# A change to a kernel

A Trainium2 kernel in raw Bass. Each change is traced through the code before it is run; then its result is given, and at the end why.

## The inputs

From the reference program:

~~~python
D_MODEL = 1024
BATCH = 1
SEQ = 256
DEPTH = 1
DEC_BATCH = 8
DEC_SEQ = 1
PAST_LEN = 1024
PAGE_SIZE = 128
H_A = 8
DH_A = 64
Q_BLOCK = 128
FORGET_BIAS = 7.0
H_B = 4
DK_B = 64
DV_B = 128
GLA_RANK = 16
GLA_TAU = 16.0
GLA_CHUNK = 64
N_EXPERTS = 32
TOP_K = 4
D_FF = 1024
SWIGLU_LIMIT = 7.0
SWIGLU_ALPHA = 1.702
MOE_BLOCK = 128
RMS_EPS = 1e-6
W_A = H_A * DH_A
WK_B = H_B * DK_B
WV_B = H_B * DV_B
IN_SIZES = (W_A, W_A, W_A, H_A, WK_B, WK_B, WV_B, WV_B, GLA_RANK, D_MODEL, D_MODEL)
D_IN = sum(IN_SIZES)
kernel_name = "fox_gla_parallel_moe_adaln_step"
_drawn_inputs = setup_inputs
def setup_inputs(seed: int = 0) -> dict:
    key = jax.random.key(seed)
    ks = jax.random.split(key, 40)
    n_pages = PAST_LEN // PAGE_SIZE
    n_phys = (DEC_BATCH * n_pages * 5) // 4
    f32 = jnp.float32
    def nrm(k, shape, scale):
        return jax.random.normal(k, shape, f32) * scale
    L = DEPTH
    d = D_MODEL
    inputs = {
        "x_prompt": nrm(ks[0], (BATCH, SEQ, d), 1.0),
        "x_sample": nrm(ks[1], (DEC_BATCH, DEC_SEQ, d), 1.0),
        "c_prompt": nrm(ks[2], (BATCH, d), 1.0),
        "c_sample": nrm(ks[3], (DEC_BATCH, d), 1.0),
        "cache_k": nrm(ks[4], (L, n_phys, PAGE_SIZE, H_A, DH_A), 1.0),
        "cache_v": nrm(ks[5], (L, n_phys, PAGE_SIZE, H_A, DH_A), 1.0),
        "cache_logf": jax.nn.log_sigmoid(FORGET_BIAS + nrm(ks[6], (L, n_phys, PAGE_SIZE, H_A), 1.0)),
        "state_gla": nrm(ks[7], (L, DEC_BATCH, H_B, DK_B, DV_B), 0.5),
        "page_table": jax.random.permutation(ks[8], n_phys)[:DEC_BATCH * n_pages]
                          .reshape(DEC_BATCH, n_pages).astype(jnp.int32),
        "g_mix": 1.0 + nrm(ks[9], (L, d), 0.01),
        "g_ffn": 1.0 + nrm(ks[10], (L, d), 0.01),
        "g_final": 1.0 + nrm(ks[11], (d,), 0.01),
        "w_ada": nrm(ks[12], (L, d, 6 * d), 0.5 * d ** -0.5),
        "b_ada": nrm(ks[13], (L, 6 * d), 0.01),
        "w_in": nrm(ks[14], (L, d, D_IN), d ** -0.5),
        "b_f": FORGET_BIAS + nrm(ks[15], (L, H_A), 0.5),
        "w_alpha": nrm(ks[16], (L, GLA_RANK, WK_B), GLA_RANK ** -0.5),
        "b_alpha": nrm(ks[17], (L, WK_B), 0.5),
        "g_gla": 1.0 + nrm(ks[18], (L, WV_B), 0.01),
        "w_branch": nrm(ks[19], (L, W_A + WV_B, d), W_A ** -0.5),
        "w_o": nrm(ks[20], (L, d, d), d ** -0.5),
        "w_router": nrm(ks[21], (L, d, N_EXPERTS), d ** -0.5),
        "b_router": nrm(ks[22], (L, N_EXPERTS), 0.01),
        "w_gu": nrm(ks[23], (L, N_EXPERTS, d, 2 * D_FF), d ** -0.5),
        "b_gu": nrm(ks[24], (L, N_EXPERTS, 2 * D_FF), 0.01),
        "w_d": nrm(ks[25], (L, N_EXPERTS, D_FF, d), D_FF ** -0.5),
        "b_d": nrm(ks[26], (L, N_EXPERTS, d), 0.01),
    }
    return inputs
def setup_inputs(seed=0):
    import zlib
    import numpy as np
    out = dict(_drawn_inputs(seed))
    spreads = {}
    factors = {'cache_k': 6.706,
     'cache_v': 5.467,
     'cache_logf': 200.0,
     'g_mix': 3.969,
     'g_ffn': 13.88,
     'g_final': 187.055,
     'g_gla': 30.05,
     'b_router': 24.821,
     'b_gu': 100.561,
     'b_d': 200.0}
    for name, (base, spread) in spreads.items():
        noise = np.random.default_rng([zlib.crc32(name.encode()), seed]).standard_normal(out[name].shape)
        drawn = base * np.exp(spread * noise) if base else spread * noise
        out[name] = __import__('jax').numpy.asarray(drawn.astype(out[name].dtype))
    for name, factor in factors.items():
        out[name] = (out[name] * factor).astype(out[name].dtype)
    return out
~~~

## The kernel

This version passes the check below. Parts that the changes do not touch are left out, as marked.

~~~python
from contextlib import ExitStack
import concourse.bass as bass
import numpy as np
from concourse import mybir
F32 = mybir.dt.float32
I32 = mybir.dt.int32
U32 = mybir.dt.uint32
ALU = mybir.AluOpType
ACT = mybir.ActivationFunctionType
AX_X = mybir.AxisListType.X
P = 128
D = 1024
KT = D // P
TP = 256
# ... lines 15 to 22 left out
NE, TOPK, FF = 32, 4, 1024
CAP = 64
PCAP = CAP - NS
QUADS = NE // 4
BIAS_QUAD = 3
PAIRS = NE // 2
MAX_ROUNDS = -(-TP // PCAP)
EPS = 1e-6
LIMIT, ALPHA = 7.0, 1.702
# ... lines 32 to 44 left out
WIN = {"qa": (QA, 512), "ka": (KA, 512), "va": (VA, 512), "fqk": (QB, 512), "vb": (VB, 512),
       "rb": (RB, 512), "ga0": (GA, 512), "ga1": (GA + 512, 512), "gb0": (GB, 512), "gb1": (GB + 512, 512)}
SLOTS = 6
PLACES = 8
SLOT = 512 * KT
H2_BANKS = (0, 1, 7, 5)
LAST = ["gb1", "ada11", "wb0", "wb1", "wo0", "wo1"]
EXPERT_SLOTS = [SLOT_OF[item] for item in LAST[0:4]] + [7] + [SLOT_OF[item] for item in LAST[4:6]] + [6]
# ... lines 53 to 59 left out
def decoder_step(nc, x_prompt, x_sample, c_prompt, c_sample, cache_k, cache_v, cache_logf, state_gla,
# ... lines 61 to 64 left out
    with ExitStack() as ctx:
# ... lines 66 to 69 left out
        ps = ctx.enter_context(nc.psum_tensor("ps", [P, 8, 512], F32))
# ... lines 71 to 76 left out
        before = sb("before", [P, P])
        after = sb("after", [P, P])
# ... lines 79 to 85 left out
        modT = sb("modT", [P, 48, 9])
        gain1 = sb("gain1", [P, KT, 9])
        gain2 = sb("gain2", [P, KT, 9])
        xT = sb("xT", [P, KT, T])
# ... lines 90 to 108 left out
        ALLP = slice(0, P)
# ... lines 110 to 115 left out
        places = [ring[:, n, :] for n in range(SLOTS)] + [early[:, 2 * D:2 * D + SLOT], zone[:, 8656:8656 + SLOT]]
# ... lines 117 to 141 left out
        attn_flat = attn[:, :, :].rearrange("p a b -> p (a b)")
# ... lines 143 to 162 left out
        acc = part(zone, ALLP, 0, KT, T)
        xg = part(zone, ALLP, 2112, KT, 4, CAP)
        gate_hid = part(zone, ALLP, 4160, 2 * FF)
        gate_v = part(zone, ALLP, 4160, FF)
        hid = part(zone, ALLP, 5184, FF)
        b_gu_rows = part(zone, ALLP, 6208, 512)
        pick = part(zone, ALLP, 6720, 2, 4, PCAP)
        put = part(zone, ALLP, 7168, 3, 4, CAP)
        putT = part(zone, ALLP, 7936, 2, T)
        place = part(zone, ALLP, 8464, 3, NE)
        gates = part(zone, ALLP, 8560, 3, NE)
        w_r = part(attn_flat, ALLP, 0, KT, NE)
        b_d_sb = k_flat[0:NE, 0:D]
        gatesT = k_flat[0:NE, D:D + T]
        logitsT = gatesT
# ... lines 178 to 183 stand in the diff
                 7: [[(zone, 0, 2 * FF)], [(oT_flat, 0, FF), (spare_1024, FF, FF)]]}
        def spare_columns(i, j, c):
            for home, c0, width in spare[i][j]:
                if c0 <= c * 512 < c0 + width:
                    return home[:, c * 512 - c0:(c + 1) * 512 - c0]
        expert_row = dec_scores[:, :, :].rearrange("p a b -> p (a b)")[:, 0:4 * CAP].rearrange("p (e c) -> p e c", c=CAP)
        at = [0]
        def tiny(rows, *dims):
# ... lines 192 to 194 left out
            return part(small, slice(0, rows), off, *dims)
# ... lines 196 to 233 left out
        g_row = tok[:, 2, :]
# ... lines 235 to 237 left out
        eps_col = tiny(P, 1)
        eps_root = tiny(P, 1)
        landed = [sem(f"landed{s}") for s in range(PLACES)]
# ... lines 241 to 250 left out
        def sig(name):
            if name not in named:
                named[name] = sem("s_" + name)
            return named[name]
# ... lines 255 to 268 left out
        def arrived(eng, item):
            eng.wait_ge(landed[landing[item][0]], landing[item][1])
        def gate_up_done(n, first):
            return n * 12 + (8 if first else 4) - SPARES
        def down_done(n, last):
            return n * 12 + (12 if last else 20) - SPARES
        def expert_load(kind, i, q, par, edge):
            at_ = 12 * par + ((i if edge else i - 4) if kind == "gu" else (8 + i if edge else 16 + i))
            at_ -= 0 if kind == "gu" and edge and isinstance(q, int) and q + par == 0 else SPARES
            slot = EXPERT_SLOTS[at_ % PLACES]
            return q * 24 + at_, slot, (q * 3 + (at_ // PLACES + 1)) * 16 + slot_count[slot]
# ... lines 280 to 286 left out
        def load_pages(eng, item, half, done, slot_free):
            slot = landing[item][0]
# ... lines 289 to 298 left out
        def _(pe):
# ... lines 300 to 415 left out
            def tiles(item, first, name, numbers, free=True):
                for i in numbers:
                    project(item, WIN[item][0] + first + i * P, P, f"{name}{i}",
                            last=(first + (i + 1) * P == WIN[item][1]), free=free)
# ... lines 420 to 460 left out
            for k in range(KT):
                pe.matmul(bank[0:HA, 0:T], w_f[:, k, :], hT[:, k, :], start=(k == 0), stop=(k == KT - 1),
                          skip_group_check=True)
                ins = pe.matmul(bank[32:48, 0:T], w_alr[:, k, :], hT[:, k, :], start=(k == 0), stop=(k == KT - 1),
                                skip_group_check=True)
# ... lines 466 to 533 left out
            def pair_scores(i):
                banks = [vector_bank(), vector_bank(ahead=1)]
                last = [None, None]
# ... lines 537 to 638 left out
            for i in range(2):
                banks, last = [vector_bank(), vector_bank(ahead=1)], [None, None]
# ... lines 641 to 648 left out
            banks, last = [scalar_bank(), scalar_bank(ahead=1)], [None, None]
# ... lines 650 to 661 left out
            for i in range(2):
                banks, last = [vector_bank(), vector_bank(ahead=1)], [None, None]
# ... lines 664 to 803 left out
            def gate_bias(par, banks):
                for c in banks:
                    for j in range(2):
                        rows = slice(NE * c, NE * c + NE)
                        pe.matmul(ps[64 * j:64 * j + CAP, c, :], expert_row[rows, 2 * par + j, :],
                                  b_gu_rows[rows, :], start=True, stop=False,
                                  skip_group_check=True)
# ... lines 811 to 818 left out
            pe.matmul(bank[:, NE:2 * NE], before[:, :], chosen[:, 1, :], start=False, stop=True)\
                .then_inc(routed("places")[0], 1)
# ... lines 821 to 825 left out
            def output_bias(q):
                pe.wait_ge(sig("b_d"), 16)
                pe.wait_ge(sig("gates"), 1)
                pe.wait_ge(sig("read"), q * 10 + 3)
# ... lines 830 to 833 left out
                for m in range(KT):
                    if m >= 2:
                        pe.wait_ge(sig("bias_taken"), m)
                    elif m == 1:
                        pe.wait_ge(sig("read"), q * 10 + 4)
                    pe.matmul(ps[:, 6 + m % 2, 0:T], b_d_sb[:, feature_columns(m)], gatesT,
                              start=True, stop=True).then_inc(sig("bias_filled"), 1)
            def gather(q, cold):
                pe.wait_ge(sig("pick_ready"), q + 1)
                for i in range(KT // 2):
                    if i >= 2:
                        pe.wait_ge(sig("read"), q * 10 + (i - 1))
                    elif not cold:
                        pe.wait_ge(sig("read"), q * 10 + (i - 1))
# ... lines 848 to 855 left out
            def gather_half(par):
                if par == 0:
                    pe.wait_ge(sig("pick_ready"), 1)
                for i in range(2):
                    if par:
                        pe.wait_ge(sig("read"), 1 + i)
# ... lines 862 to 869 left out
            def expert_slot(kind, i, q, par, edge):
                _, slot, value = expert_load(kind, i, q, par, edge)
                pe.wait_ge(landed[slot], value)
                return places[slot]
            def gate_up(q, par, edge, cold, half_by_half=False, between=None, by_tile=False):
                n = q * 2 + par
                if not cold:
                    if par == 0:
                        pe.wait_ge(sig("rows_ready"), q + 1)
                    pe.wait_ge(sig("up_clipped"), n)
                    gate_bias(par, range(4))
                for k in range(KT):
                    in_spare = cold and edge and k >= KT - SPARES
                    if cold and edge and k == KT - SPARES:
                        pe.wait_ge(sig("spares_landed"), 16 * sum(len(h) for i in range(KT - SPARES, KT) for h in spare[i]))
                    if by_tile and not in_spare:
                        w = expert_slot("gu", k, q, par, edge)[:, 0:2 * 2 * FF].rearrange("p (j c) -> p j c", j=2)
                    elif k % 2 == 0 and not in_spare:
                        w_two = [expert_slot("gu", k + j, q, par, edge)[:, 0:2 * 2 * FF].rearrange("p (k c) -> p k c", k=2)
                                 for j in range(2)]
                    if k % 2 == 0 and (cold or (par == 1 and half_by_half)):
                        pe.wait_ge(sig("read"), 1 + k // 4 + 2 * par)
                    elif k % 2 == 0 and par == 0:
                        pe.wait_ge(sig("read"), q * 10 + (k // 2 + 1))
                    for c in range(4):
                        for j in range(2):
                            cols = slice(c * 512, (c + 1) * 512)
                            rows = spare_columns(k, j, c) if in_spare else w[:, j, cols] if by_tile else w_two[j][:, k % 2, cols]
                            ins = pe.matmul(ps[64 * j:64 * j + CAP, c, :], xg[:, k, 2 * par + j, :], rows,
                                            start=False, stop=(k == KT - 1), skip_group_check=True)
                            if not by_tile and k % 2 == 1 and c == 3:
                                ins.then_inc(sig("slots_used"), 1)
                    if by_tile:
                        ins.then_inc(sig("spares_used" if in_spare else "slots_used"), 1)
                    if between is not None and k % 2 == 1:
                        between(k // 2)
# ... lines 906 to 915 stand in the diff
                ins.then_inc(sig("filled"), 1)
            def turn_hidden(q, par, first, last_rnd=None, after_bias=False):
                pe.wait_ge(sig("hid_ready"), q * 2 + (par + 1))
                for g in range(2):
                    if last_rnd is not None:
                        pe.wait_ge(sig("half_added"), last_rnd * 2 * KT + (7 + g))
                    if par == 0 or first:
                        pe.wait_ge(sig("read"), q * 10 + (3 + 2 * par + g))
# ... lines 924 to 927 left out
                    for k in range(4):
                        ins = transpose(ps[:, 6 + g, k * P:(k + 1) * P], hid[:, hidden_columns(4 * g + k)])
                    ins.then_inc(sig("filled"), 1)
            def turn_put(q, last=False):
                pe.wait_ge(sig("put_ready"), q + 1)
                for par in range(2):
                    if last:
                        pe.wait_ge(sig("added"), q * KT + (par - 1 + KT))
                    else:
                        pe.wait_ge(sig("read"), q * 10 + (7 + par))
                    for t, (t0, tn) in enumerate(TOK_TILES):
# ... lines 939 to 961 stand in the diff
                                            w[j][:, kk, c * 512:(c + 1) * 512],
# ... lines 963 to 972 stand in the diff
                                    start=True, stop=True)
                ins.then_inc(sig("g_filled"), 1)
            def early_half(rnd, q):
                pe.wait_ge(sig("ye_ready"), (q - 1) * 2 + 1)
                for m in range(KT):
                    if m >= 2:
                        pe.wait_ge(sig("half_added"), rnd * 2 * KT + (m - 1))
                    else:
                        pe.wait_ge(sig("read"), q * 10 + (3 + m))
                    pe.matmul(ps[:, 6 + m % 2, 0:T], ye_tok[0][:, feature_columns(m)], putT[:, 0, :],
                              start=True, stop=True).then_inc(sig("half_summed"), 1)
            def half_products(rnd, q, blocks):
                for m in blocks:
                    if m >= 2:
# ... lines 987 to 995 stand in the diff
                return pe.matmul(ps[:, m, 0:T], ye_tok[1][:, feature_columns(m)], putT[:, 1, :], start=True, stop=True)
            def final_turns(rnd, q, t):
                for m in range(KT):
                    if t == 0 and m == 0:
                        pe.wait_ge(sig("samples_half"), rnd + 1)
# ... lines 1001 to 1003 left out
                    ins = transpose(ps[:, 2 * t + m // 4, feature_columns(m % 4)], xT[:, m, t * P:(t + 1) * P])
                ins.then_inc(sig("x2_turned"), 1)
            def final_sample_turns(rnd):
                pe.wait_ge(sig("x2_samples"), rnd + 1)
                for m in range(KT):
                    ins = transpose(ps[0:NS, 4 + m // 4, feature_columns(m % 4)], xT[:, m, TP:T])
                ins.then_inc(sig("x2_turned"), 1)
            def last_quad(rnd, q):
# ... lines 1012 to 1036 stand in the diff
                final_sample_turns(rnd)
            def combine(q, pars=(0, 1)):
                pe.wait_ge(sig("ye_ready"), q * 2 + 2)
                pe.wait_ge(sig("read"), q * 10 + 10)
                for m in range(KT):
                    if m >= 2:
                        pe.wait_ge(sig("added"), q * KT + (KT + m - 1))
                    else:
                        pe.wait_ge(sig("read"), q * 10 + (15 + m))
# ... lines 1046 to 1049 left out
            def quad(q, first, cold, bias=False):
                if bias:
                    output_bias(q)
                gate_up(q, 0, first, cold, by_tile=first)
                if first:
                    if cold:
                        gather_half(1)
# ... lines 1057 to 1067 stand in the diff
            def one_round(rnd):
                q = rnd * QUADS
                cold = isinstance(rnd, int)
                if not cold:
                    pe.wait_ge(sig("added"), q * KT + KT)
                    pe.wait_ge(sig("x2_samples"), rnd)
                    pe.wait_ge(sig("y_ready"), rnd * 3)
                if cold:
# ... lines 1076 to 1078 left out
                quad(q, True, cold)
                with pe.Fori(1, BIAS_QUAD) as i:
                    quad(q + i, False, False)
                quad(q + BIAS_QUAD, False, False, bias=cold)
                with pe.Fori(BIAS_QUAD + 1, QUADS - 1) as i:
# ... lines 1084 to 1093 left out
        def _(act):
# ... lines 1095 to 1114 left out
            def copy_out(dst, name, rows=P, cols=T, func=ACT.Copy, scale=1.0):
# ... lines 1116 to 1119 left out
                nc.scalar.activation(dst, src, func, scale=scale).then_inc(scalar_free, 1)
# ... lines 1121 to 1136 left out
            def take_rows(n, bank_no):
# ... lines 1138 to 1140 left out
                nc.scalar.activation(mod_rows, ps[:, bank_no, :], ACT.Copy).then_inc(sig(f"mod{n}_rows"), 1)
            def take_half_rows(half):
                act.wait_ge(sig("mod0_full"), half + 1)
                nc.scalar.activation(mod_rows[:, half * 256:half * 256 + 256], ps[:, 5, half * 256:half * 256 + 256],
                                     ACT.Copy).then_inc(sig("mod0_rows"), 1)
            take_half_rows(0)
            act.wait_ge(sig("gain1"), 1)
            for k in range(1, KT, 2):
                nc.scalar.activation(hT[:, k, 0:TP], hT[:, k, 0:TP], ACT.Copy,
                                     scale=gain1[:, k, 0:1]).then_inc(sig("h_odd"), 1)
# ... lines 1151 to 1237 left out
            for off in (6336, 1056):
                late = part(zone, ALLP, off, 2 * T)
# ... lines 1240 to 1249 left out
            for f in range(2):
                other = slice(64 - 64 * f, 128 - 64 * f)
                nc.scalar.activation(kd_tok[other, :, :, :].rearrange("p i c k -> p (i c k)"), take(f"kd_tok{f}")[other, :],
                                     ACT.Copy).then_inc(scalar_free, 1)
# ... lines 1254 to 1259 left out
            def squares(x_ready, sq_ready):
                for k in range(KT):
                    act.wait_ge(sig(x_ready), k + 1)
                    nc.scalar.activation(sq_zone[:, k % 4, :], xT[:, k, :], ACT.Square).then_inc(sig(sq_ready), 1)
# ... lines 1264 to 1267 left out
            for n in range(4):
                t, g = n // 2, n % 2
                act.wait_ge(sig("h2_full"), n + 1)
                nc.scalar.activation(tok[:, t, g * 512:(g + 1) * 512], ps[:, H2_BANKS[n], :], ACT.Copy,
                                     scale=x1_inv[:, t:t + 1]).then_inc(sig("h2_tok"), 1)
            act.wait_ge(*routed("top_shift"))
            nc.scalar.activation(logits, logits, ACT.Exp).then_inc(sig("top_exp"), 1)
            def take_gathered(q):
                for i in range(KT // 2):
                    act.wait_ge(sig("filled"), q * 10 + (i + 1))
                    for kk in range(2):
                        k = 2 * i + kk
                        ins = nc.scalar.activation(
                            xg[:, k, :, 0:PCAP],
                            ps[:, 6 + i % 2, kk * 4 * PCAP:(kk + 1) * 4 * PCAP].rearrange("p (e s) -> p e s", s=PCAP),
                            ACT.Identity, bias=modT[:, 24 + k, 0:1], scale=gain2[:, k, 0:1])
                    ins.then_inc(sig("read"), 1)
            def take_half(par):
                for i in range(2):
                    act.wait_ge(sig("filled"), 2 * par + i + 1)
                    for kk in range(4):
                        k = 4 * i + kk
                        ins = nc.scalar.activation(
                            xg[:, k, 2 * par:2 * par + 2, 0:PCAP],
                            ps[:, 6 + i, kk * 2 * PCAP:(kk + 1) * 2 * PCAP].rearrange("p (e s) -> p e s", s=PCAP),
                            ACT.Identity, bias=modT[:, 24 + k, 0:1], scale=gain2[:, k, 0:1])
                    ins.then_inc(sig("read"), 1)
            def sigmoid(q, par):
                act.wait_ge(sig("gate_ready"), q * 2 + (par + 1))
# ... lines 1297 to 1303 stand in the diff
                    act.wait_ge(sig("filled"), q * 10 + (5 + 2 * par + g))
                    nc.scalar.activation(hidT[:, 4 * g:4 * g + 4, :].rearrange("p a b -> p (a b)"), ps[:, 6 + g, :],
                                         ACT.Copy).then_inc(sig("read"), 1)
            def take_put(q, last=False):
                for par in range(2):
                    act.wait_ge(sig("filled"), q * 10 + ((7 if last else 9) + par))
                    nc.scalar.activation(putT[:, par, :], ps[:, 6 + par, 0:T], ACT.Copy).then_inc(sig("read"), 1)
            def take_output(q, par, last=False):
                act.wait_ge(sig("slots_used"), down_done(q * 2 + par, last))
                for c in range(2):
                    ins = nc.scalar.activation(ye_tok[par][:, c * 512:(c + 1) * 512], ps[:, 4 + c, :], ACT.Copy)
                ins.then_inc(sig("ye_ready"), 1)
            def finish(rnd, q):
                nc.scalar.activation(eps_root, eps_col, ACT.Sqrt)
                act.wait_ge(sig("down_half"), rnd + 1)
                nc.scalar.activation(ye_tok[1][:, 0:512], ps[:, 4, :], ACT.Copy).then_inc(sig("ye_half"), 1)
                act.wait_ge(sig("slots_used"), down_done(q * 2 + 1, True))
                nc.scalar.activation(ye_tok[1][:, 512:1024], ps[:, 5, :], ACT.Copy).then_inc(sig("ye_ready"), 1)
                for t in range(3):
# ... lines 1323 to 1325 left out
                                         ACT.Square, accum_out=x2_ss[0:rows, t:t + 1]).then_inc(sig("x2_sq"), 1)
                    act.wait_ge(sig("x2_sq"), rnd * 3 + (t + 1))
                    nc.scalar.activation(x2_inv[0:rows, t:t + 1], x2_ss[0:rows, t:t + 1], ACT.Sqrt,
                                         bias=eps_col[0:rows, 0:1], scale=1.0 / D).then_inc(sig("x2_roots"), 1)
            def last_quad(rnd, q):
# ... lines 1331 to 1349 stand in the diff
                    take_output(q - 1, 1)
                take_hidden(q, 0)
                sigmoid(q, 1)
                take_output(q, 0)
                take_hidden(q, 1)
                take_put(q)
                take_gathered(q + 1)
            def one_round(rnd):
                q = rnd * QUADS
# ... lines 1359 to 1377 left out
        def _(dve):
            steps = [0]
            def chain(ins):
                steps[0] += 1
                ins.then_inc(vstep, 1)
                dve.wait_ge(vstep, steps[0])
# ... lines 1384 to 1407 left out
            V.tensor_scalar(rstd, ssq, 1.0 / D, EPS, ALU.mult, ALU.add).then_inc(sig("x_var"), 1)
# ... lines 1409 to 1520 left out
            def by_tile(ap):
# ... lines 1522 to 1766 left out
            for m in range(KT):
# ... lines 1768 to 1780 left out
                V.tensor_tensor(xT[:, m, TP:T], xT[:, m, TP:T], tmp, ALU.add).then_inc(sig("x1"), 1)
# ... lines 1782 to 1787 left out
            V.tensor_scalar(x1_inv, ps[:, 7, 0:3 + NS], 1.0 / D, EPS, ALU.mult, ALU.add).then_inc(routed("x1_var")[0], 1)
# ... lines 1789 to 1813 left out
            dve.wait_ge(*routed("places"))
# ... lines 1815 to 1835 left out
            def swiglu(q, par, first, after_turn=None):
                n = q * 2 + par
                if isinstance(n, int) and n == 0:
                    dve.wait_ge(sig("spares_used"), SPARES)
                dve.wait_ge(sig("slots_used"), gate_up_done(n, first))
                V.tensor_scalar(gate_v, ps[:, 0:2, :].rearrange("p a b -> p (a b)"),
                                LIMIT, None, ALU.min).then_inc(sig("gate_ready"), 1)
                if after_turn is not None:
                    dve.wait_ge(sig("filled"), after_turn)
                V.tensor_scalar(hid, ps[:, 2:4, :].rearrange("p a b -> p (a b)"),
                                LIMIT, -LIMIT, ALU.min, ALU.max).then_inc(sig("up_clipped"), 1)
                dve.wait_ge(sig("up_clipped"), n + 1)
                V.scalar_tensor_tensor(out=hid, in0=hid, scalar=1.0, in1=gate_v, op0=ALU.add, op1=ALU.mult)\
                    .then_inc(sig("up_times_gate"), 1)
                dve.wait_ge(sig("up_times_gate"), n + 1)
                dve.wait_ge(sig("sig_ready"), n + 1)
                V.tensor_tensor(hid, hid, sig_v, ALU.mult).then_inc(sig("hid_ready"), 1)
            def add_quad(q):
                for m in range(KT):
# ... lines 1855 to 1884 stand in the diff
                    V.tensor_tensor(acc[:, m, :], acc[:, m, :], ps[:, 6 + m % 2, 0:T], ALU.add)\
                        .then_inc(sig("half_added"), 1)
                dve.wait_ge(sig("half_added"), rnd * 2 * KT + KT)
# ... lines 1888 to 1905 stand in the diff
                    chain(V.memset(put, 0.0))
                set_put(q, qq)
                if first:
                    dve.wait_ge(sig("put_ready"), q + 1)
                else:
                    add_quad(q - 1)
                set_pick(qq + 1)
                if cold:
                    V.memset(acc, 0.0).then_inc(sig("added"), KT)
                    dve.wait_ge(sig("added"), KT)
                swiglu(q, 1, False, q * 10 + 6 if first else None)
                set_rows(qq + 1)
            def one_round(rnd):
                q = rnd * QUADS
                cold = isinstance(rnd, int)
# ... lines 1921 to 1941 left out
            def finish(rnd, q):
# ... lines 1943 to 1945 left out
                for m in range(KT):
                    dve.wait_ge(sig("summed"), q * KT + (m + 1))
                    V.scalar_tensor_tensor(out=xT[:, m, 0:TP], in0=ps[:, m, 0:TP], scalar=modT[:, 40 + m, 0:1],
                                           in1=xT[:, m, 0:TP], op0=ALU.mult, op1=ALU.add).then_inc(sig("added"), 1)
# ... lines 1950 to 1952 left out
                V.tensor_tensor(xT[:, :, TP:T], xT[:, :, TP:T], qk_new, ALU.add).then_inc(sig("x2_samples"), 1)
# ... lines 1954 to 1987 left out
            with dve.If(rounds > 1):
                with dve.Fori(1, rounds) as rnd:
                    one_round(rnd)
                V.memset(eps_root, EPS).then_inc(sig("rounds_done"), 1)
        @block.sync
        def _(sp):
# ... lines 1994 to 1999 left out
            def load(item):
# ... lines 2001 to 2007 left out
                if item[0:3] == "ada":
# ... lines 2009 to 2016 left out
                    sp.dma_start(dst[:, 0:4096].rearrange("p (k c) -> p k c", k=2),
                                 w_ada[0].rearrange("(k p) c -> p k c", p=P)[
                                     :, 2 * kp:2 * kp + 2, part_no * 2048:(part_no + 1) * 2048])\
                        .then_inc(landed[s], 16)
# ... lines 2021 to 2025 left out
                elif item in WIN:
                    c0, n_cols = WIN[item]
                    for kk in range(2):
                        sp.dma_start(by_feature(dst[:, 0:n_cols * KT])[:, :, kk, :],
                                     w_in_rows[:, :, kk, c0:c0 + n_cols]).then_inc(landed[s], 16)
# ... lines 2031 to 2036 left out
                elif item == "state":
                    sp.dma_start(dst[:, 0:NS * 2 * DV].rearrange("p (a v) -> p a v", v=DV),
                                 state_gla[0].rearrange("b (i f) k v -> (f k) (b i) v", f=2))\
                        .then_inc(landed[s], 16)
                else:
                    w = w_branch if item[1] == "b" else w_o
                    r = int(item[2:])
                    sp.dma_start(dst[:, 0:4096].rearrange("p (k c) -> p k c", k=4),
                                 w[0].rearrange("(k p) c -> p k c", p=P)[:, 4 * r:4 * r + 4, :])\
                        .then_inc(landed[s], 16)
# ... lines 2047 to 2066 left out
            gu = w_gu[0].rearrange("e (u p k) c -> e u p k c", p=P, k=2)
            dn = w_d[0].rearrange("e (u p k) c -> e u p (k c)", p=P, k=4)
# ... lines 2069 to 2072 left out
            def load_expert(kind, q, qq, par, edge, phase_one=False, by_tile=False):
                for i in range(8 if kind == "gu" else 4):
                    number, slot, _ = expert_load(kind, i, q, par, edge)
                    if phase_one and edge:
                        if i == 2:
                            sp.wait_ge(sig("gla_done"), 1)
                            sp.wait_ge(sig("gla_stored"), 32)
                            load_spare(6, 0, 0)
                            load_spare(6, 1, 0)
                            load_spare(6, 1, 1)
                        if i == 4:
                            sp.wait_ge(sig("mixed"), 1)
                        if i == 5:
                            load_spare(7, 0, 0)
                            load_spare(7, 1, 0)
                        if i >= KT - SPARES:
                            continue
                    if phase_one and number < PLACES:
                        earlier = (LAST[0:4] + ["mixed"] + LAST[4:6] + ["wo1"])[number]
                        if earlier != "mixed":
                            sp.wait_ge(*freed[earlier])
                    else:
                        sp.wait_ge(sig("slots_used"), number + (1 - PLACES))
                    if kind == "gu" and by_tile:
                        sp.dma_start(places[slot][:, 0:4 * FF].rearrange("p (j c) -> p j c", j=2),
                                     gu[bass.ds(qq * 4 + 2 * par, 2), i // 2, :, i % 2, :].rearrange("e p c -> p e c"))\
                            .then_inc(landed[slot], 16)
                    elif kind == "gu":
                        sp.dma_start(places[slot][:, 0:4 * FF].rearrange("p (k c) -> p k c", k=2),
                                     gu[bass.ds(qq * 4 + 2 * par + i % 2, 1), i // 2, :, :, :].rearrange("e p k c -> (e p) k c"))\
                            .then_inc(landed[slot], 16)
                    else:
# ... lines 2105 to 2118 stand in the diff
                if phase_one:
                    load_spare(7, 1, 1)
                else:
                    sp.wait_ge(sig("y_ready"), rnd * 3)
                load_expert("gu", q0, 0, 0, True, phase_one, by_tile=True)
                load_expert("gu", q0, 0, 1, False, phase_one, by_tile=True)
                load_expert("dn", q0, 0, 0, False)
                with sp.Fori(1, QUADS - 1) as i:
                    load_expert("gu", q0 + i, i, 0, False)
                    load_expert("dn", q0 + (i - 1), i - 1, 1, False)
                    load_expert("gu", q0 + i, i, 1, False)
                    load_expert("dn", q0 + i, i, 0, False)
# ... lines 2131 to 2139 stand in the diff
            with sp.If(rounds > 1):
                with sp.Fori(1, rounds) as rnd:
                    load_round(rnd)
                sp.wait_ge(sig("rounds_done"), 1)
            for t in range(2):
# ... lines 2145 to 2239 left out
~~~

## The check

Each version is built for the chip and then run in the instruction-level simulator with its race detector on. The run must end, and the outputs must be finite and agree with the reference within bounds. A version can fail by a data race, a semaphore race, a deadlock, NaN or inf, wrong values, a read of memory that it has not written, or a refusal by the build. The simulator fills memory that was never written with NaN and refuses most reads of bytes that still belong to an earlier tile.

## Change 1, to the kernel above

~~~diff
--- before.py
+++ after.py
@@ -178,6 +178,7 @@
         sq_zone = part(zone, ALLP, 2112, 4, T)
         hidT = oT[:, :, :].rearrange("p a b -> p (a b)")[:, 0:KT * P].rearrange("p (k c) -> p k c", c=P)
         sig_v = attn_flat[:, 0:FF]
+        last_hidT = attn_flat[:, 0:KT * P].rearrange("p (k c) -> p k c", c=P)
         ye_tok = [v_tok[:, :, :].rearrange("p a b -> p (a b)"), gla_S[:, :, :, :].rearrange("p a b c -> p (a b c)")]
         oT_flat = oT[:, :, :].rearrange("p a b -> p (a b)")
         spare = {6: [[(gate_hid, 0, 2 * FF)], [(ye_tok[0], 0, FF), (ye_tok[1], FF, FF)]],
@@ -906,10 +907,7 @@
             def hidden_columns(k):
                 return slice((k // 4) * 4 * P + k % 4, (k // 4 + 1) * 4 * P, 4)
             def turn_last_hidden(rnd, q, g):
-                if g == 0:
-                    pe.wait_ge(sig("hid_half"), rnd + 1)
-                else:
-                    pe.wait_ge(sig("hid_ready"), q * 2 + 2)
+                pe.wait_ge(sig("hid_ready"), q * 2 + 2)
                 pe.wait_ge(sig("g_taken"), rnd * 2 + (g + 1))
                 for k in range(4):
                     ins = transpose(ps[:, 6 + g, k * P:(k + 1) * P], hid[:, hidden_columns(4 * g + k)])
@@ -939,23 +937,16 @@
                         ins = transpose(ps[:, 6 + par, t0:t0 + tn],
                                         put[0:tn, t, 2 * par:2 * par + 2, :].rearrange("p e s -> p (e s)"))
                     ins.then_inc(sig("filled"), 1)
-            def down(q, par, edge, cold, rnd=0, in_rows=False):
+            def down(q, par, cold=False):
                 n = q * 2 + par
                 if not cold:
                     pe.wait_ge(sig("ye_ready"), n)
                 for k in range(KT):
                     s, kk = k // 4, k % 4
                     if kk == 0:
-                        pe.wait_ge(sig("read"), q * 10 + (5 + (4 if in_rows else 2) * par + s))
-                        slots = [expert_load("dn", 2 * s + j, q, par, edge)[1] for j in range(2)]
-                        w = [places[slot][:, 0:4096].rearrange("p (k c) -> p k c", k=4) for slot in slots]
-                    if in_rows and k == 2:
-                        turn_last_hidden(rnd, q, 1)
-                    if in_rows and kk < 3:
-                        pe.wait_ge(sig(f"late{3 * s + kk}"), rnd * 32 + 32)
-                    elif in_rows or kk == 0:
-                        for j in range(2):
-                            expert_slot("dn", 2 * s + j, q, par, edge)
+                        pe.wait_ge(sig("read"), q * 10 + (5 + 2 * par + s))
+                        w = [expert_slot("dn", 2 * s + j, q, par, False)[:, 0:4096].rearrange("p (k c) -> p k c", k=4)
+                             for j in range(2)]
                     for c in range(2):
                         for j in range(2):
                             ins = pe.matmul(ps[64 * j:64 * j + CAP, 4 + c, :], hidT[:, k, j * CAP:(j + 1) * CAP],
@@ -963,10 +954,38 @@
                                             start=(k == 0), stop=(k == KT - 1), skip_group_check=True)
                             if kk == 3 and c == 1:
                                 ins.then_inc(sig("slots_used"), 1)
-                        if in_rows and k == KT - 1 and c == 0:
+            def last_down(rnd, q, par):
+                pe.wait_ge(sig("ye_ready"), q * 2 + par)
+                hidden = last_hidT if par else hidT
+                for k in range(KT):
+                    s, kk = k // 4, k % 4
+                    if kk == 0:
+                        pe.wait_ge(sig("read"), q * 10 + (5 + 4 * par + s))
+                        slots = [expert_load("dn", 2 * s + j, q, par, par == 1)[1] for j in range(2)]
+                        w = [places[slot][:, 0:4096].rearrange("p (k c) -> p k c", k=4) for slot in slots]
+                    if par == 0 and k in (4, 5):
+                        final_row(q, k - 4)
+                    if par == 0 and k == 6:
+                        turn_last_hidden(rnd, q, 0)
+                        turn_last_hidden(rnd, q, 1)
+                    if kk < 3:
+                        pe.wait_ge(sig(f"late{3 * s + kk}"), rnd * 64 + 32 * (par + 1))
+                    else:
+                        for j in range(2):
+                            expert_slot("dn", 2 * s + j, q, par, par == 1)
+                    for c in range(2):
+                        for j in range(2):
+                            ins = pe.matmul(ps[64 * j:64 * j + CAP, 4 + c, :], hidden[:, k, j * CAP:(j + 1) * CAP],
+                                            w[j][:, kk, c * 512:(c + 1) * 512],
+                                            start=(k == 0), stop=(k == KT - 1), skip_group_check=True)
+                            if kk == 3 and c == 1:
+                                ins.then_inc(sig("slots_used"), 1)
+                        if par == 1 and k == KT - 1 and c == 0:
                             ins.then_inc(sig("down_half"), 1)
-            def final_row(rnd, g):
-                pe.wait_ge(sig("half_added"), rnd * 2 * KT + (KT + 7 + g))
+                    if par == 1 and k < 5:
+                        half_products(rnd, q, range(max(0, 2 * k - 1), min(KT, 2 * k + 1)))
+            def final_row(q, g):
+                pe.wait_ge(sig("read"), q * 10 + (7 + g))
                 for k in range(4):
                     col = vecT[:, VEC_ROWS["g_final"][0] + 4 * g + k:VEC_ROWS["g_final"][0] + 4 * g + k + 1]
                     ins = pe.matmul(ps[:, 6 + g, feature_columns(k)], col.to_broadcast([P, P]), ident[:, :],
@@ -987,9 +1006,7 @@
                         pe.wait_ge(sig("half_added"), rnd * 2 * KT + (KT + m - 1))
                     else:
                         pe.wait_ge(sig("ye_ready"), q * 2 + 1)
-                        pe.wait_ge(sig("read"), q * 10 + (7 + m))
-                        if m == 0:
-                            pe.wait_ge(sig("read"), q * 10 + 8)
+                        pe.wait_ge(sig("read"), q * 10 + (9 + m))
                     pe.matmul(ps[:, 6 + m % 2, 0:T], ye_tok[0][:, feature_columns(m)], putT[:, 0, :],
                               start=True, stop=True).then_inc(sig("half_summed"), 1)
             def final_products(m):
@@ -1012,25 +1029,20 @@
                 def between(s):
                     if s == 0:
                         turn_put(q, True)
-                    elif s == 1:
-                        half_products(rnd, q, range(6))
-                    elif s == 2:
-                        half_products(rnd, q, range(6, KT))
                 gate_up(q, 0, False, False)
                 early_half(rnd, q)
-                down(q - 1, 1, False, False)
+                down(q - 1, 1)
                 turn_hidden(q, 0, False, rnd)
                 combine(q - 1, (1,))
-                down(q, 0, True, False)
-                gate_up(q, 1, True, False, between=between, by_tile=True)
-                final_row(rnd, 0)
-                final_row(rnd, 1)
-                turn_last_hidden(rnd, q, 0)
-                down(q, 1, True, False, rnd, in_rows=True)
+                gate_up(q, 1, False, False, between=between, by_tile=True)
+                last_down(rnd, q, 0)
+                last_down(rnd, q, 1)
                 pe.wait_ge(sig("ye_half"), rnd + 1)
                 for m in range(KT):
                     if m == 4:
                         pe.wait_ge(sig("ye_ready"), q * 2 + 2)
+                    if m >= 6:
+                        pe.wait_ge(sig("half_added"), rnd * 2 * KT + (KT + m + 1))
                     final_products(m).then_inc(sig("summed"), 1)
                 for t in range(2):
                     final_turns(rnd, q, t)
@@ -1057,11 +1069,11 @@
                     gate_up(q, 1, False, False, cold, by_tile=True)
                     turn_hidden(q, 0, first)
                 else:
-                    down(q - 1, 1, False, False)
+                    down(q - 1, 1)
                     turn_hidden(q, 0, first, after_bias=bias)
                     combine(q - 1)
                     gate_up(q, 1, False, False)
-                down(q, 0, False, cold)
+                down(q, 0, cold)
                 turn_hidden(q, 1, first)
                 turn_put(q)
                 gather(q + 1, False)
@@ -1297,7 +1309,7 @@
                 nc.scalar.activation(sig_v, gate_v, ACT.Sigmoid, scale=ALPHA).then_inc(sig("sig_ready"), 1)
             def take_last_hidden(q, g):
                 act.wait_ge(sig("filled"), q * 10 + (9 + g))
-                nc.scalar.activation(hidT[:, 4 * g:4 * g + 4, :].rearrange("p a b -> p (a b)"), ps[:, 6 + g, :],
+                nc.scalar.activation(last_hidT[:, 4 * g:4 * g + 4, :].rearrange("p a b -> p (a b)"), ps[:, 6 + g, :],
                                      ACT.Copy).then_inc(sig("read"), 1)
             def take_hidden(q, par):
                 for g in range(2):
@@ -1331,19 +1343,15 @@
                 sigmoid(q, 0)
                 take_output(q - 1, 1)
                 take_hidden(q, 0)
-                take_output(q, 0, True)
                 take_put(q, True)
-                act.wait_ge(sig("gate_half"), rnd + 1)
-                nc.scalar.activation(sig_v[:, 0:512], gate_v[:, 0:512], ACT.Sigmoid, scale=ALPHA)\
-                    .then_inc(sig("sig_half"), 1)
+                sigmoid(q, 1)
                 for g in range(2):
                     act.wait_ge(sig("g_filled"), rnd * 2 + (g + 1))
-                    nc.scalar.activation(g_row[:, g * 512:(g + 1) * 512], ps[:, 6 + g, :], ACT.Copy).then_inc(sig("g_taken"), 1)
-                take_last_hidden(q, 0)
-                act.wait_ge(sig("gate_ready"), q * 2 + 2)
-                nc.scalar.activation(sig_v[:, 512:1024], gate_v[:, 512:1024], ACT.Sigmoid, scale=ALPHA)\
-                    .then_inc(sig("sig_ready"), 1)
-                take_last_hidden(q, 1)
+                    nc.scalar.activation(g_row[:, g * 512:(g + 1) * 512], ps[:, 6 + g, :], ACT.Copy)\
+                        .then_inc(sig("g_taken"), 1)
+                for g in range(2):
+                    take_last_hidden(q, g)
+                take_output(q, 0)
             def quad(q, first):
                 sigmoid(q, 0)
                 if not first:
@@ -1855,30 +1863,6 @@
                     dve.wait_ge(sig("summed"), q * KT + (m + 1))
                     V.tensor_tensor(acc[:, m, :], acc[:, m, :], ps[:, 6 + m % 2, 0:T], ALU.add)\
                         .then_inc(sig("added"), 1)
-            def last_swiglu(rnd, q):
-                n = q * 2 + 1
-                dve.wait_ge(sig("slots_used"), gate_up_done(n, True))
-                for half in range(2):
-                    cols = slice(512 * half, 512 * half + 512)
-                    V.tensor_scalar(gate_v[:, cols], ps[:, half, :], LIMIT, None, ALU.min)\
-                        .then_inc(sig("gate_ready" if half else "gate_half"), 1)
-                    ins = V.tensor_scalar(hid[:, cols], ps[:, 2 + half, :], LIMIT, -LIMIT, ALU.min, ALU.max)
-                    if half == 0:
-                        chain(ins)
-                    else:
-                        ins.then_inc(sig("up_clipped"), 1)
-                        dve.wait_ge(sig("up_clipped"), n + 1)
-                    ins = V.scalar_tensor_tensor(out=hid[:, cols], in0=hid[:, cols], scalar=1.0, in1=gate_v[:, cols],
-                                                 op0=ALU.add, op1=ALU.mult)
-                    if half == 0:
-                        chain(ins)
-                        dve.wait_ge(sig("sig_half"), rnd + 1)
-                    else:
-                        ins.then_inc(sig("up_times_gate"), 1)
-                        dve.wait_ge(sig("up_times_gate"), n + 1)
-                        dve.wait_ge(sig("sig_ready"), n + 1)
-                    V.tensor_tensor(hid[:, cols], hid[:, cols], sig_v[:, cols], ALU.mult)\
-                        .then_inc(sig("hid_ready" if half else "hid_half"), 1)
             def last_quad(rnd, q, qq):
                 for m in range(KT):
                     dve.wait_ge(sig("half_summed"), rnd * 2 * KT + (m + 1))
@@ -1888,18 +1872,21 @@
                 swiglu(q, 0, False)
                 set_put(q, qq)
                 add_quad(q - 1)
+                V.memset(eps_col, EPS)
+                swiglu(q, 1, False)
+                def into_tokens(m):
+                    dve.wait_ge(sig("half_added"), rnd * 2 * KT + (KT + m + 1))
+                    V.scalar_tensor_tensor(out=xT[:, m, 0:TP], in0=acc[:, m, 0:TP], scalar=modT[:, 40 + m, 0:1],
+                                           in1=xT[:, m, 0:TP], op0=ALU.mult, op1=ALU.add)
                 for m in range(KT):
                     dve.wait_ge(sig("half_summed"), rnd * 2 * KT + (KT + m + 1))
                     V.tensor_tensor(acc[:, m, :], acc[:, m, :], ps[:, 6 + m % 2, 0:T], ALU.add)\
                         .then_inc(sig("half_added"), 1)
-                V.memset(eps_col, EPS)
-                dve.wait_ge(sig("half_added"), rnd * 2 * KT + 2 * KT)
-                for m in range(KT):
-                    V.scalar_tensor_tensor(out=xT[:, m, 0:TP], in0=acc[:, m, 0:TP], scalar=modT[:, 40 + m, 0:1],
-                                           in1=xT[:, m, 0:TP], op0=ALU.mult, op1=ALU.add)
+                    if m:
+                        into_tokens(m - 1)
+                into_tokens(KT - 1)
                 chain(V.tensor_tensor(acc[:, :, TP:T], acc[:, :, TP:T], modT[:, 40:40 + KT, 1:9], ALU.mult))
                 chain(V.tensor_tensor(xT[:, :, TP:T], xT[:, :, TP:T], acc[:, :, TP:T], ALU.add))
-                last_swiglu(rnd, q)
             def quad(q, qq, first, cold):
                 swiglu(q, 0, first)
                 if cold:
@@ -2105,14 +2092,14 @@
                         sp.dma_start(places[slot][:, 0:4 * D],
                                      dn[bass.ds(qq * 4 + 2 * par + i % 2, 1), i // 2, :, :].rearrange("e p c -> (e p) c"))\
                             .then_inc(landed[slot], 16)
-            def load_last_down(q):
+            def load_last_down(q, par):
                 for s_ in range(2):
-                    pieces = [expert_load("dn", 2 * s_ + j, q, 1, True) for j in range(2)]
+                    pieces = [expert_load("dn", 2 * s_ + j, q, par, par == 1) for j in range(2)]
                     sp.wait_ge(sig("slots_used"), pieces[1][0] + (1 - PLACES))
                     for kk in range(4):
                         for j, (number, slot, _) in enumerate(pieces):
                             sp.dma_start(places[slot][:, kk * D:(kk + 1) * D],
-                                         dn[2 * (PAIRS - 1) + j, s_, :, kk * D:(kk + 1) * D])\
+                                         dn[2 * (PAIRS - 2 + par) + j, s_, :, kk * D:(kk + 1) * D])\
                                 .then_inc(landed[slot] if kk == 3 else sig(f"late{3 * s_ + kk}"), 16)
             def load_round(rnd):
                 q0, phase_one = rnd * QUADS, isinstance(rnd, int)
@@ -2131,9 +2118,9 @@
                 last = q0 + (QUADS - 1)
                 load_expert("gu", last, QUADS - 1, 0, False)
                 load_expert("dn", last - 1, QUADS - 2, 1, False)
-                load_expert("dn", last, QUADS - 1, 0, True)
-                load_expert("gu", last, QUADS - 1, 1, True, by_tile=True)
-                load_last_down(last)
+                load_expert("gu", last, QUADS - 1, 1, False, by_tile=True)
+                load_last_down(last, 0)
+                load_last_down(last, 1)
             load_round(0)
             sp.wait_ge(sig("rounds"), 1)
             rounds = sp.value_load(rounds_i[0:1, 0:1], min_val=1, max_val=MAX_ROUNDS)
~~~

### Trace

1. Hunks in the diff's order.
 - `last_hidT`: new view over `attn_flat` columns 0..1023.
 - `turn_last_hidden`: one `hid_ready` wait for both g, beside the `g_taken` wait; banks 6 and 7.
 - `down`: loses edge, rows and late handling.
 - `last_down`: new; banks 4 and 5, `late0`..`late5`, `landed`, `slots_used`, `down_half`.
 - `final_row`: now waits on `read`.
 - `half_products`: `read` targets 9 and 10.
 - `last_quad` on PE: new order, plus `half_added` waits for m >= 6.
 - `quad`: call signatures.
 - ACT: last hidden into `last_hidT`; plain `sigmoid`; `take_output(q, 0)` comes last.
 - DVE: `last_swiglu` removed, `into_tokens` interleaved with the adds.
 - SP: `load_last_down(q, par)` called twice; gate/up of pair 1 loaded with edge False.

2. Numbering of weight pieces. With edge False, gate/up of par 1 takes `12 + i - 4`, offsets 8..15. Down of par 0 takes `16 + i`, offsets 16..19. Down of par 1 with edge True takes `12 + 8 + i`, offsets 20..23. All are reduced by SPARES. SP issues 8..15, 16..19, 20..23, and PE uses them in that order. The next round starts at 24(q+1)+0. `gate_up_done(2q+1, False)` is 24q+16-SPARES, `down_done(2q, False)` is 24q+20-SPARES, and `down_done(2q+1, True)` is 24q+24-SPARES. All match: eight increments per gate/up, four per down. The expert index `2 * (PAIRS - 2 + par) + j` gives 28, 29 and 30, 31, which is right.

3. `read` counts in the last quad: hidden par 0 gives 5, 6; `take_put(q, True)` gives 7, 8; `take_last_hidden` gives 9, 10. `final_row(q, g)` waits for 7+g, which empties bank 6+g. `last_down` par 1 waits for 5+4+s = 9, 10. `half_products` m = 0, 1 wait for 9, 10, so banks 6 and 7 are free. These agree.

4. Can the new order deadlock? PE at k = 4, 5 fills the gain rows, and ACT takes them after `sigmoid(q, 1)`. That sigmoid needs `gate_ready` from DVE `swiglu(q, 1)`, which needs slots_used 24q+16-SPARES, already reached by `gate_up(q, 1)`. At k = 6 PE waits for `hid_ready` 2q+2 and `g_taken`, and both follow. ACT then copies the last hidden rows and waits for `down_done(2q, False)`, which PE reaches at k = 7. Par 1 waits for ye_ready 2q+1, given by that copy. No cycle appears.

5. Does `last_hidT` collide with `sig_v`, which covers the same 1024 columns? DVE reads `sig_v` in the product that increments `hid_ready`. PE waits for that count before its transposes, and ACT writes `last_hidT` only after `filled`. The overwrite is ordered. `hidT` remains intact for par 0 at k = 6, 7, which explains the separate buffer.

6. PSUM banks. Par 1 enters banks 4 and 5 after ye_ready 2q+1, when ACT has copied both. The interleaved products use banks 6 and 7 and alternate with DVE adds through `half_added`. Calls at k = 0..4 give ranges 0; 1..2; 3..4; 5..6; 7, covering eight blocks. `final_products(6)` and `(7)` wait for `rnd*16+15` and `+16`, so DVE has finished those banks. Banks 0..3 were read before `hid_ready`. No conflict.

7. DVE. `into_tokens(m)` waits for the half_added count of block m before reading `acc`. In round 0 its `xT` writes precede two chained operations, and the last one's vstep wait passes only after that operation. `eps_col` is set before `swiglu(q, 1)`, whose later increments ACT waits on. Nothing there breaks in round 0.

8. Now the `late` semaphores. SP writes, for both pairs:
`.then_inc(landed[slot] if kk == 3 else sig(f"late{3 * s_ + kk}"), 16)`.
Each name receives two DMAs per pair, so 32 from par 0 and 32 from par 1 in a round. PE waits
`pe.wait_ge(sig(f"late{3 * s + kk}"), rnd * 64 + 32 * (par + 1))`.
In round 0 that is 32 for par 0 and 64 for par 1. Is par 1's increment held until par 0's wait has passed?

9. SP's only gate for par 1 is `slots_used >= pieces[1][0] + (1 - PLACES)`. For s_ = 0 the second piece is 24q+21-SPARES, so the gate is 24q+14-SPARES. `gate_up(q, 1)` increments once per tile from 24q+9-SPARES to 24q+16-SPARES, so it opens after k = 5. For s_ = 1 the gate is 24q+16-SPARES, reached at the end of `gate_up`. Both open before `last_down(rnd, q, 0)` makes any `late` wait. For par 0 the gates are 24q+10-SPARES and 24q+12-SPARES, slightly earlier.

10. So with `late0` at 0, SP can issue two par 0 DMAs and then two par 1 DMAs on the same semaphore without waiting for any completion. Their slots differ (offsets 16, 17 against 20, 21), so slot reuse adds no order. PE's wait for 32 can be filled partly by par 1's engines while some par 0 engine is unfinished.

11. Does SP's issue order save it? The Trainium skill page on DMA bandwidth and descriptors says completion is not FIFO per issuing engine, and that two in-flight DMAs sharing a semaphore can let an earlier wait pass before its own data has landed. It asks for one semaphore per in-flight slot. The replaced code had a single pair per round on each `late` name, waiting for the full `rnd * 32 + 32`. Par 1's wait for 64 is a full total and is sound; par 0's wait for 32 is not. All six names have the fault. The `landed[slot]` wait comes only at kk = 3, after the kk = 0..2 matmuls, so it does not cover them.

12. Remaining places: operands keep their engines and legal memories, and `last_hidT` fits exactly where `sig_v` fits. The other reorderings closed. The consequence of step 10 could also be a matmul reading weight bytes that a DMA is still writing, but its root is the ambiguous wait. The order problem exists on every run regardless of timing, so a detector of wait and increment order should meet it in the last quad of round 0. The forecast is a semaphore race on `late0`, possibly named for another of the six.

Verdict before the run: it fails with a semaphore race (chance of passing: 8 in 100).

### Result

The version failed with a semaphore race.

~~~text
SemaphoreRace: PE (I-3201) waits for semaphore $192 s_late0 >= 32, which can be met by SP (I-9619) (incremented it to 16), SP (I-9620) (incremented it to 32) and also by SP (I-9637) (incremented it to 48), SP (I-9638) (incremented it to 64): on hardware the wait may pass after either.
~~~

## Trying a fix

Steps 8 to 11 found this fault. I-3201 is pair 0's PE wait for 32 on `s_late0`; I-9619 and I-9620 are pair 0's two copies, and I-9637 and I-9638 are pair 1's, issued by SP without waiting for them. All six `late` names share it.

~~~diff
--- before.py
+++ after.py
@@ -2093,9 +2093,11 @@
                                      dn[bass.ds(qq * 4 + 2 * par + i % 2, 1), i // 2, :, :].rearrange("e p c -> (e p) c"))\
                             .then_inc(landed[slot], 16)
-            def load_last_down(q, par):
+            def load_last_down(rnd, q, par):
                 for s_ in range(2):
                     pieces = [expert_load("dn", 2 * s_ + j, q, par, par == 1) for j in range(2)]
                     sp.wait_ge(sig("slots_used"), pieces[1][0] + (1 - PLACES))
                     for kk in range(4):
+                        if par == 1 and kk < 3:
+                            sp.wait_ge(sig(f"late{3 * s_ + kk}"), rnd * 64 + 32)
                         for j, (number, slot, _) in enumerate(pieces):
                             sp.dma_start(places[slot][:, kk * D:(kk + 1) * D],
@@ -2120,6 +2122,6 @@
                 load_expert("dn", last - 1, QUADS - 2, 1, False)
                 load_expert("gu", last, QUADS - 1, 1, False, by_tile=True)
-                load_last_down(last, 0)
-                load_last_down(last, 1)
+                load_last_down(rnd, last, 0)
+                load_last_down(rnd, last, 1)
             load_round(0)
             sp.wait_ge(sig("rounds"), 1)
~~~

SP now issues pair 1's copies on each `late` name only after pair 0's 32 have arrived, so these increments are ordered after the ones that PE's first wait counts. The totals `rnd * 64 + 32` and `+ 64` stay right in every round, and no semaphore is added. SP waits only for copies it has already issued, so no cycle arises. What remains is a second fault in the reordered quad that the race hid. Chance of passing: 83 in 100.

The patched version passed the check.

The run confirms that holding pair 1's copies behind `late{3 * s_ + kk}` at `rnd * 64 + 32` ends the race; the patched version was not run on a chip. It cures the fault but adds more order than needed: pair 1's copy on a name can no longer be in flight with pair 0's on it, and the copies that follow in SP's program order are held behind the same wait. Names per pair would keep that overlap, if enough semaphores are left for them. The try's sentence that a second fault remains in the reordered quad was wrong as far as the check shows: the run found none. The rest of the change stands.

## Why change 1 failed

The Trainium skill page on DMA bandwidth and descriptors supplies the rule: completion is not FIFO per issuing engine, and two DMAs in flight on one semaphore can let the earlier wait pass early. Before the change each `late` name served one pair per round, and PE waited for its full total.

A chip could be harmed too (not run): the kk = 0 matmul may read weight bytes that have not landed.

The trace in hindsight. The forecast was right, and for the reported cause. Steps 8 to 10 decided it: 32 increments per pair on one name, a par 0 wait for 32, and par 1 gates of 24q+14-SPARES and 24q+16-SPARES that open during `gate_up(q, 1)`. Recounted, those steps hold. Step 11 rightly names what protected the old code.

The result settles the doubt about `late0`. The message names no other `late` semaphore, so step 11's claim for all six rests on the code, where the same wait and gates apply. The patched version keeps the reorderings of steps 3 to 7, so in the simulator they did not fail.

To carry over. When a load path that signals by a named semaphore is called a second time, check whether the second call's DMAs can be issued before the wait on the first call's count has passed. If they can, and nothing else orders them after the first call's completions, a partial total on the shared name does not show which data landed.
